# A change to a kernel

A Trainium2 kernel in raw Bass. Each change is traced through the code before it is run; then its result is given, and at the end why.

## The inputs

From the reference program:

~~~python
D_MODEL = 1024
BATCH = 1
SEQ = 256
DEPTH = 2
N_META = 16
ATT_BLOCK = 128
ATT_HEADS = 16
ATT_HEAD_DIM = 64
DN_HEADS = 8
DN_HEAD_DIM = 128
DN_CONV = 4
DN_CHUNK = 64
FFN_DIM = 2816
FFN_CONV = 3
N_ATTN_LAYERS = (DEPTH + 1) // 2
N_DN_LAYERS = DEPTH // 2
ATT_HD = ATT_HEADS * ATT_HEAD_DIM
DN_HD = DN_HEADS * DN_HEAD_DIM
ATT_IN = 4 * ATT_HD + ATT_HEADS
DN_IN = 4 * DN_HD + 2 * DN_HEADS
EPS = 1e-6
NEG = -1e30
N_A = DEPTH // 2
N_B = DEPTH - N_A
H_A = 16
NOPE_A = 64
ROPE_A = 32
V_A = 64
Q_LORA = 768
KV_LORA = 256
WIDTH_A = H_A * V_A
QBLOCK = 128
H_B = 16
HD_B = 64
WIDTH_B = H_B * HD_B
MOBA_BLOCK = 256
MOBA_TOPK = 3
QCHUNK = 8
THETA = 10000.0
LN_EPS = 1e-5
RMS_EPS = 1e-6
ALPHA = (2 * DEPTH) ** 0.25
BETA = (8 * DEPTH) ** (-0.25)
_drawn_inputs = setup_inputs
def setup_inputs(seed=0):
    out = dict(first_inputs(seed))
    for name, value in second_inputs(seed + 1).items():
        if name != "x":
            out[name + "_2"] = value
    return out
def setup_inputs(seed=0):
    import zlib
    import numpy as np
    out = dict(_drawn_inputs(seed))
    spreads = {}
    factors = {'mla_q_norm_2': 8.0, 'mla_kv_norm_2': 8.0}
    for name, (base, spread) in spreads.items():
        noise = np.random.default_rng([zlib.crc32(name.encode()), seed]).standard_normal(out[name].shape)
        drawn = base * np.exp(spread * noise) if base else spread * noise
        out[name] = __import__('jax').numpy.asarray(drawn.astype(out[name].dtype))
    for name, factor in factors.items():
        out[name] = (out[name] * factor).astype(out[name].dtype)
    return out
~~~

## The kernel

This version passes the check below. Parts that the changes do not touch are left out, as marked.

~~~python
from contextlib import ExitStack
import numpy as np
import concourse.bass as bass
from concourse import mybir
F32 = mybir.dt.float32
F32R = mybir.dt.float32r
ALU = mybir.AluOpType
ACT = mybir.ActivationFunctionType
AX = mybir.AxisListType.X
P = 128
D = 1024
KT = D // P
# ... lines 13 to 19 left out
DNH = 8
C = 96
NC = 3
TP = C * NC
PAD = TP - T
SLOTS = 3
LEVELS = 5
# ... lines 27 to 38 left out
def tables():
# ... lines 40 to 76 left out
    lev = [((j // (2 * b) == i // (2 * b)) & (i % (2 * b) < b) & (j % (2 * b) >= b)) * 1.0
           for b in (BASE << n for n in range(LEVELS - 1))]
# ... lines 79 to 134 left out
        before = self.base + self.n
# ... lines 136 to 143 left out
def build(nc, x, table, params, w, out):
# ... lines 145 to 151 left out
    with ctx:
# ... lines 153 to 257 left out
        d_in = put("d_in", [DNH, TP], C)
# ... lines 259 to 296 left out
        dn = {n: sem("dn_" + n) for n in (
            "tap", "conv", "sq", "ssq", "root", "inv", "gate", "bq", "bk", "row", "diff", "kn", "qn", "vt", "vt_out",
            "kk", "qq", "kt", "kt_out", "dec", "erow", "at", "qk", "qd", "raw", "negexp", "fixed", "two", "rows", "bg", "bgt",
            "pair", "clear", "x", "x_out", "dd", "d", "t", "d_in", "ks", "r", "u", "u_out", "o", "o_out", "s_up", "s_new",
# ... lines 301 to 1205 left out
        def ffn_dve(dve, st, f):
            o0 = 0 if f == 0 else META
            def step(u, r):
# ... lines 1209 to 1211 left out
                for back in (1, 2):
                    lo = max(o0, back)
                    for half, y in ((0, g_y), (1, u_y)):
                        ins = nc.vector.scalar_tensor_tensor(y[:, r, lo:T], bank[2 * r + half][:, lo - back:T - back],
                                                             conv_w(f, j, half, 2 - back), y[:, r, lo:T], ALU.mult, ALU.add)
                        if back == 1:
# ... lines 1218 to 1220 left out
                    if back == 1:
# ... lines 1222 to 1254 left out
        def dn_pe(pe):
# ... lines 1256 to 1287 left out
                        spread_decay(0)
                    if d == DNH - 2 and which == 3:
                        pe.wait_ge(dn["bgt_out"], 1)
                    feature(d, which)
                    if d and which < 2:
                        head_sum(d - 1, which)
                    if d == DNH - 2 and which == 0:
                        turn_gates()
            def spread_norm(h):
                if h == 0:
                    pe.wait_ge(dn["inv"], 1)
                    pe.wait_ge(dn["rows"], 3)
                wait(pe, dn["qn"], h)
                wait(pe, dn["kn"], h)
                nc.tensor.matmul(bank[1][:, 0:T], sel_r[:, DNH + h, :], inv_r[:, 0, :], start=True, stop=True).then_inc(dn["bk"], 1)
                nc.tensor.matmul(bank[0][:, 0:T], sel_r[:, h, :], inv_r[:, 0, :], start=True, stop=True).then_inc(dn["bq"], 1)
            def spread_decay(h):
                if h == 0:
                    pe.wait_ge(dn["rows"], 3)
                    pe.wait_ge(dn["fixed"], 2)
                wait(pe, dn["dec"], h)
                gc_of = sum_gc_r[:, 0:C]
                nc.tensor.matmul(bank[5][0:C, 0:TP], gc_of, rows_d[:, h, :], start=True, stop=False)
                for c in range(NC):
                    cc = slice(c * C, (c + 1) * C)
                    nc.tensor.matmul(bank[5][0:C, cc], rows_d[:, h, cc], gc_neg_r[:], start=False, stop=False)
                nc.tensor.matmul(bank[5][0:C, 0:TP], ident_r[:], later_r[:], start=False, stop=True).then_inc(dn["diff"], 1)
                wait(pe, dn["erow"], h)
                nc.tensor.matmul(bank[4][:, 0:TP], sum_gc_r, rows_d[:, h, :], start=True, stop=True).then_inc(dn["row"], 1)
            def turn_values(h):
                wait(pe, dn["vt_out"], h - 1)
                if h == DNH - 1:
                    pe.wait_ge(dn["v_last"], 1)
                for c in range(NC):
                    mm = nc.tensor.transpose(bank[6 + h % 2][0:C, c * P:(c + 1) * P], v_all[:, h, c * C:(c + 1) * C], ident)
                mm.then_inc(dn["vt"], 1)
            def prepare(h):
                pe.wait_ge(dn["kn"], h + 1)
                pe.wait_ge(dn["qn"], h + 1)
                if h == 0:
                    pe.wait_ge(dn["conv"], 3 * DNH)
                    pe.wait_ge(dn["root"], 1)
                wait(pe, dn["at"], h)
                wait(pe, dn["qk"], h)
                for c in range(NC):
                    cc = slice(c * C, (c + 1) * C)
                    mm = nc.tensor.matmul(kq_psum[:, c, 0:2 * C], kn_all[:, h, cc], kq_all[:, h, :, cc], start=True, stop=True)
                mm.then_inc(dn["kk"], 1)
                wait(pe, dn["kt_out"], NC * h)
                for c in range(NC):
                    mm = nc.tensor.transpose(bank[2][0:C, c * P:(c + 1) * P], kn_all[:, h, c * C:(c + 1) * C], ident)
                mm.then_inc(dn["kt"], 1)
            def compact(h):
                pe.wait_ge(dn["pair"], h + 1)
                if h == 0:
                    pe.wait_ge(dn["gate"], DNH)
                for c in range(NC):
                    n = (h * NC + c) * BASE
                    mm = nc.tensor.matmul(bank[3][0:C, n:n + BASE], x_st[:, h % 4, c * C:(c + 1) * C], tb("own_place"),
                                          start=True, stop=True)
                mm.then_inc(dn["block"], 1)
            small_pe(pe, "w_beta_a", bank[3][:, 0:T], 64)
            for d in range(DNH):
                project(d)
            spread_norm(0)
            for h in range(DNH):
                if h + 1 < DNH:
                    spread_norm(h + 1)
                    spread_decay(h + 1)
                prepare(h)
                if h:
                    compact(h - 1)
            pe.wait_ge(dn["kt_out"], NC * DNH)
            pe.wait_ge(dn["at"], DNH)
            pe.wait_ge(dn["qk"], DNH)
            compact(DNH - 1)
            pe.wait_ge(dn["low"], 1)
            pe.wait_ge(dn["from"], 16)
            for k in range(BASE - 1, 0, -1):
                nc.tensor.matmul(bank[ROW_BANK[k - 1]][0:C, 0:DNH * NC * k], row_from[:, (k - 1) * C:k * C],
# ... lines 1368 to 1374 stand in the diff
                    mm = nc.tensor.matmul(left(bank[n % 2][0:C, cc], n // DNH), a_tr[:, n % DNH, cc],
                                          left(d_in[:, n % DNH, cc], n // DNH), start=True, stop=True)
# ... lines 1377 to 1382 stand in the diff
                    mm = nc.tensor.matmul(right(bank[2 + n % 2][0:C, cc], n // DNH), x_slot(n)[:, cc],
                                          right(d_tr[:, n % DNH, cc], n // DNH), start=True, stop=True)
                mm.then_inc(dn["dd"], 1)
            def turn(n):
                pe.wait_ge(dn["d"], n + 1)
                wait(pe, dn["d_in"], n - 1)
                for c in range(NC):
                    cc = slice(c * C, (c + 1) * C)
# ... lines 1391 to 1404 stand in the diff
                pe.wait_ge(dn["osq"], hd + 1)
                if hd == 0:
                    pe.wait_ge(dn["s_new"], 2 * DNH)
                n_t = width(TAIL)
                for g in range(GROUPS):
                    at = TAIL[0] + g * n_t
                    mm = nc.tensor.matmul(bank[6][ROW * g:ROW * (g + 1), 0:n_t], tb("two_of")[:, ROW - hd:2 * ROW - hd],
                                          sq[:, hd % 2, at:at + n_t], start=hd == 0, stop=hd == DNH - 1)
                mm.then_inc(dn["osum"], 1)
            for c in range(NC):
                cc = slice(c * C, (c + 1) * C)
                def first_half(hd):
                    g = c * DNH + hd
                    if c:
                        pe.wait_ge(dn["s_new"], g - DNH + 1)
                        wait(pe, dn["r"], g - 1 - DNH)
                        nc.tensor.matmul(bank[hd % 2][0:C, 0:P], kn_all[:, hd, cc], s_t[:, hd, :], start=True,
                                         stop=True).then_inc(dn["ks"], 1)
                def second_half(hd):
                    g = c * DNH + hd
                    if c:
                        pe.wait_ge(dn["r"], g + 1 - DNH)
                        rhs = r_st[:, hd % 2, :]
                    else:
                        rhs = vb_all[:, hd, 0, :]
                        if hd == 0:
                            pe.wait_ge(dn["d"], LEVELS * DNH)
                            pe.wait_ge(dn["vt_out"], DNH)
                    wait(pe, dn["u_out"], g - 1)
                    nc.tensor.matmul(bank[2 + hd % 2][0:C, 0:P], d_tr[:, hd, cc], rhs, start=True, stop=True).then_inc(dn["u"], 1)
                def third(hd):
                    g = c * DNH + hd
                    pe.wait_ge(dn["u_out"], g + 1)
                    wait(pe, dn["o_out"], g - 1)
                    if c:
                        nc.tensor.matmul(bank[4 + hd % 2][:, 0:C], s_t[:, hd, :], qd_all[:, hd, cc], start=True, stop=False)
                    nc.tensor.matmul(bank[4 + hd % 2][:, 0:C], u_st[:, hd % 2, :], qk_all[:, hd, cc], start=c == 0,
                                     stop=True).then_inc(dn["o"], 1)
                    if c < NC - 1:
                        wait(pe, dn["s_new"], g - 1)
                        nc.tensor.matmul(bank[6 + hd % 2][:, 0:P], kd_all[:, hd, c, :], u_st[:, hd % 2, :], start=True,
                                         stop=True).then_inc(dn["s_up"], 1)
                for hd in range(DNH + (2 if c < NC - 1 else 4)):
                    if hd < DNH:
                        first_half(hd)
                    if 0 <= hd - 1 < DNH:
                        second_half(hd - 1)
                    if 0 <= hd - 2 < DNH:
                        third(hd - 2)
                    if c == NC - 1 and hd >= 4:
                        squares(hd - 4)
            def spread_o(hd):
                n_t, (b0, at) = width(TAIL), O_SPREAD[hd]
                for g in range(GROUPS):
                    r = slice(ROW * g, ROW * (g + 1))
                    mm = nc.tensor.matmul(bank[b0 + g][:, at:at + n_t], tb("row_to")[r, hd * P:(hd + 1) * P], rstd[r, 0:n_t],
                                          start=True, stop=True)
                mm.then_inc(dn["ospread"], 1)
            keep_clock(8)
            pe.wait_ge(dn["oinv"], 1)
            for hd in range(DNH):
                spread_o(hd)
            for k in range(KT - 2):
                pe.wait_ge(dn["olo"], k + 1)
                for j in range(4):
                    out_part(pe, "w_dn_out", "post2", o_op, TAIL, None, False, j, [k])
            pe.wait_ge(dn["olo"], KT)
            for j in range(4):
                out_part(pe, "w_dn_out", "post2", o_op, TAIL, None, False, j, [KT - 2, KT - 1])
            def add(j):
                out_add(pe, "w_dn_out", "post2", TAIL, False, j)
            add(0)
            out_part(pe, "w_dn_out", "post2", o_op, TAIL, None, False, 4, range(KT))
            add(1)
            add(2)
            out_part(pe, "w_dn_out", "post2", o_op, TAIL, None, False, 5, range(KT))
            add(3)
            add(4)
            out_part(pe, "w_dn_out", "post2", o_op, TAIL, None, False, 6, range(KT))
            add(5)
# ... lines 1485 to 1490 left out
        def dn_act(act, st):
# ... lines 1492 to 1603 left out
            for n in range((LEVELS - 1) * DNH):
                act.wait_ge(dn["t"], n + 1)
                src, dst = by_chunk(bank[4 + n % 2][0:C, 0:TP]), by_chunk((d_in if n >= DNH else d_tr)[:, n % DNH, :])
                if n >= DNH:
                    src, dst = lower(src, n // DNH), lower(dst, n // DNH)
                nc.scalar.activation(dst, src, ACT.Copy).then_inc(dn["d_in"], 1)
# ... lines 1610 to 1640 left out
        def dn_dve(dve, st):
# ... lines 1642 to 1646 left out
            def conv(d, which, y):
                dve.wait_ge(dn["tap"], 3 * d + which + 1)
                for back in (1, 2, 3):
                    ins = nc.vector.scalar_tensor_tensor(y[:, d, PAD + back:TP], dn_bank(d, which)[:, 0:T - back],
                                                         dn_conv_w(d, which, 3 - back), y[:, d, PAD + back:TP], ALU.mult, ALU.add)
                    if back < 3:
# ... lines 1653 to 1674 left out
                st.settle()
                st(nc.vector.tensor_scalar(g_pad[bb, PAD:TP], sd_c[bb], neg_a[bb], None, ALU.mult))
                st.settle()
                for c in range(NC):
                    cc = slice(c * C, (c + 1) * C)
                    ins = nc.vector.tensor_tensor_scan(bg[bb, cc], one_row[bb, 0:C], g_pad[bb, cc], 0.0, ALU.mult, ALU.add)
                    st(ins) if c < NC - 1 else ins.then_inc(dn["bg"], 1)
            def two_parts():
                dve.wait_ge(dn["bg"], 2)
                st.settle()
                st(nc.vector.tensor_copy(rows_d[0:64, 0, :], bg[0:64]))
                st.settle()
                st(nc.vector.tensor_copy(bg_two[0:64], rows_d[0:64, 0, :].bitcast(F32)))
                st(nc.vector.tensor_tensor(bg_two[64:128], bg[0:64], rows_d[0:64, 0, :].bitcast(F32), ALU.subtract))
            def own_rows():
                st.settle()
                nc.vector.tensor_tensor(rows_d[:], bg_two[:].unsqueeze(1).to_broadcast([P, DNH, TP]),
                                        tb("own_head").unsqueeze(2).to_broadcast([P, DNH, TP]), ALU.mult).then_inc(dn["rows"], 1)
            def selectors(half):
                rows = slice(DNH * half, DNH * (half + 1))
                nc.vector.tensor_tensor(sel_r[:, rows, :], ones.unsqueeze(1).to_broadcast([P, DNH, P]),
                                        tb("own_half")[:, rows].unsqueeze(2).to_broadcast([P, DNH, P]), ALU.mult).then_inc(dn["rows"], 1)
            def inverses():
                n_t = width(FULL)
                high, both = inv_r[:, 1, 0:n_t], inv_r[:, 1, n_t:2 * n_t]
                dve.wait_ge(dn["root"], 1)
                st(nc.vector.reciprocal(rstd[:, 0:n_t], root[:, 0:n_t]))
                st.settle()
                st(nc.vector.tensor_copy(high, rstd[:, 0:n_t]))
                st.settle()
                st(nc.vector.scalar_tensor_tensor(both, high.bitcast(F32), tb("minus_low"), rstd[:, 0:n_t], ALU.mult, ALU.add))
                st.settle()
                nc.vector.tensor_tensor(grouped(inv_r[:, 0, :]), both.bitcast(F32).unsqueeze(1).to_broadcast([P, GROUPS, n_t]),
                                        tb("own_group").unsqueeze(2).to_broadcast([P, GROUPS, n_t]), ALU.mult).then_inc(dn["inv"], 1)
            def gate_factors():
                dve.wait_ge(dn["eg"], 1)
                st(nc.vector.tensor_scalar(nbz[:], eg_t[:], -1.0, None, ALU.mult))
            def normalise(h):
                dve.wait_ge(dn["bk"], h + 1)
                nc.vector.tensor_tensor(kn_all[:, h, PAD:TP], kn_all[:, h, PAD:TP], bank[1][:, 0:T], ALU.mult).then_inc(dn["kn"], 1)
                dve.wait_ge(dn["bq"], h + 1)
                nc.vector.scalar_tensor_tensor(qd_all[:, h, PAD:TP], qd_all[:, h, PAD:TP], P ** -0.5, bank[0][:, 0:T],
                                               ALU.mult, ALU.mult).then_inc(dn["qn"], 1)
            def prep(h):
                dve.wait_ge(dn["kk"], h + 1)
                dve.wait_ge(dn["dec"], h + 1)
                dve.wait_ge(dn["bgt_out"], 1)
                for c in range(NC):
                    cc = slice(c * C, (c + 1) * C)
                    ins = nc.vector.scalar_tensor_tensor(a_tr[:, h, cc], kq_psum[:, c, 0:C], bg_t[:, c, h:h + 1], dec[:, h % 2, cc],
                                                         ALU.mult, ALU.mult)
                    st(ins) if c < NC - 1 else ins.then_inc(dn["at"], 1)
                dve.wait_ge(dn["erow"], h + 1)
                dve.wait_ge(dn["qn"], h + 1)
                nc.vector.tensor_tensor(qd_all[:, h, :], qd_all[:, h, :], e_row[:, h % 2, :], ALU.mult).then_inc(dn["qd"], 1)
                nc.vector.tensor_tensor(by_chunk(qk_all[:, h, :]), kq_psum[:, :, C:2 * C], by_chunk(dec[:, h % 2, :]), ALU.mult).then_inc(dn["qk"], 1)
            for d in range(DNH):
                project(d)
                if d == 3:
                    gates()
                if d == 4:
                    two_parts()
                if d == 5:
                    own_rows()
                if d in (1, 2):
                    selectors(d - 1)
            normalise(0)
            for h in range(DNH):
                if h + 1 < DNH:
                    normalise(h + 1)
                prep(h)
            st.settle()
            dve.wait_ge(dn["kt_out"], NC * DNH)
            gate_factors()
            dve.wait_ge(dn["unit"], 1)
            inv3, part3 = by_block(inv_b), by_block(part_b)
            for k in range(BASE - 1, 0, -1):
                dve.wait_ge(dn["rows8"], BASE - k)
                row = bank[ROW_BANK[k - 1]][0:C, 0:DNH * NC * k].rearrange("p (n t) -> p n t", t=k)
                st(nc.vector.tensor_tensor(part3[:, :, 0:k], inv3[:, :, k:k + 1].to_broadcast([C, DNH * NC, k]), row, ALU.mult))
# ... lines 1755 to 1765 stand in the diff
                    dve.wait_ge(dn["clear"], lv)
                    wait(dve, dn["dd"], n - DNH - 1)
                    dve.wait_ge(dn["x"], n - DNH + 1)
# ... lines 1769 to 1774 stand in the diff
                    k, lv = n - 2, (n - 2) // DNH
                    dve.wait_ge(dn["dd"], k - DNH + 1)
                    nc.vector.tensor_tensor(upper(by_chunk(d_tr[:, k % DNH, :]), lv), upper(by_chunk(d_tr[:, k % DNH, :]), lv),
                                            upper(by_chunk(bank[2 + k % 2][0:C, 0:TP]), lv), ALU.subtract).then_inc(dn["d"], 1)
            for c in range(NC):
                def residual(hd):
                    g = (c - 1) * DNH + hd
                    dve.wait_ge(dn["ks"], g + 1)
                    dve.wait_ge(dn["u"], c * DNH + hd - 1)
                    dve.wait_ge(dn["vt_out"], DNH)
                    nc.vector.scalar_tensor_tensor(r_st[:, hd % 2, :], bank[hd % 2][0:C, 0:P], nbz[:, c, hd:hd + 1],
                                                   vb_all[:, hd, c, :], ALU.mult, ALU.add).then_inc(dn["r"], 1)
                def state(hd):
                    g = c * DNH + hd
                    dve.wait_ge(dn["s_up"], g + 1)
                    if c == 0:
                        nc.vector.tensor_copy(s_t[:, hd, :], bank[6 + hd % 2][:, 0:P]).then_inc(dn["s_new"], 1)
                    else:
                        nc.vector.scalar_tensor_tensor(s_t[:, hd, :], s_t[:, hd, :], g_last[:, hd, c:c + 1],
                                                       bank[6 + hd % 2][:, 0:P], ALU.mult, ALU.add).then_inc(dn["s_new"], 1)
                def gated(hd):
                    dve.wait_ge(dn["o_out"], 2 * DNH + hd + 1)
                    dve.wait_ge(dn["gates"], 1)
                    nc.vector.tensor_tensor(o_gate[:, hd, TAIL[0]:T], o_raw[:, hd, PAD + TAIL[0]:TP], o_gate[:, hd, TAIL[0]:T],
                                            ALU.mult).then_inc(dn["ot"], 1)
                for hd in range(DNH + (2 if c < NC - 1 else 4)):
                    if hd < DNH and c:
                        residual(hd)
                    if 2 <= hd < DNH + 2 and c < NC - 1:
                        state(hd - 2)
                    if c == NC - 1 and hd >= 4:
                        gated(hd - 4)
            dve.wait_ge(dn["oroot"], 1)
            n_t = width(TAIL)
            nc.vector.reciprocal(rstd[:, 0:n_t], root[:, 0:n_t]).then_inc(dn["oinv"], 1)
            dve.wait_ge(dn["ot"], DNH)
            for hd in range(DNH + 1):
                if hd < DNH:
                    dve.wait_ge(dn["ospread"], DNH if hd else 1)
                    b0, at = O_SPREAD[hd]
                    o_cols = grouped(o_gate[:, hd, TAIL[0]:T])
                    nc.vector.scalar_tensor_tensor(o_cols, o_cols, pr("o_gain"), banks[:, b0:b0 + 4, at:at + n_t],
                                                   ALU.mult, ALU.mult).then_inc(dn["onorm"], 1)
                if hd:
                    dve.wait_ge(dn["ohi"], hd)
                    nc.vector.tensor_tensor(o_lo[:, hd - 1, TAIL[0]:T], o_gate[:, hd - 1, TAIL[0]:T],
                                            o_hi[:, hd - 1, TAIL[0]:T].bitcast(F32), ALU.subtract).then_inc(dn["olo"], 1)
            out_dve(dve, "w_dn_out")
        def left(ap, lv):
            b = BASE << (lv - 1)
            return ap[:, 0:b] if C % (2 * b) else ap.rearrange("p (n a b) -> p n a b", a=2, b=b)[:, :, 0, :]
        def right(ap, lv):
            b = BASE << (lv - 1)
            return ap[:, b:min(2 * b, C)] if C % (2 * b) else ap.rearrange("p (n a b) -> p n a b", a=2, b=b)[:, :, 1, :]
        def by_block(ap):
# ... lines 1830 to 1835 stand in the diff
            b = BASE << (lv - 1)
            if C % (2 * b):
                return ap[:, :, 0:b] if which == 0 else ap[:, :, b:min(2 * b, C)]
            return ap.rearrange("p c (n a b) -> p c n a b", a=2, b=b)[:, :, :, which, :]
        def lower(ap, lv):
            return half_of(ap, lv, 0)
        def upper(ap, lv):
            return half_of(ap, lv, 1)
        def dn_pool(pool):
            pool.wait_ge(chunk_used, chunk("w_dn", DNH - 1, 3) + 1)
            nc.gpsimd.tensor_copy(by_block(inv_b), tb("own_place").unsqueeze(1).to_broadcast([C, DNH * NC, BASE])).then_inc(dn["unit"], 1)
            for n in range(DNH):
                pool.wait_ge(dn["at"], n + 1)
                if n >= 4:
                    pool.wait_ge(dn["block"], n - 3)
                split = "p (c b t) -> p c b t"
                blocks_of = tb("own_block").unsqueeze(1).unsqueeze(3).to_broadcast([C, NC, C // BASE, BASE])
                nc.gpsimd.tensor_tensor(x_st[:, n % 4, :].rearrange(split, c=NC, t=BASE), a_tr[:, n, :].rearrange(split, c=NC, t=BASE),
                                        blocks_of, ALU.mult).then_inc(dn["pair"], 1)
            for lv in range(1, LEVELS):
                pool.wait_ge(dn["block"], DNH)
                if lv >= 3:
                    pool.wait_ge(dn["dd"], (lv - 2) * DNH)
                half = lv % 2 * 2
                nc.gpsimd.memset(x_st[:, half:half + 2, :], 0.0).then_inc(dn["clear"], 1)
        def latent_pe(pe):
            c0, c1 = META, T
            two_products(pe, "w_latent", (bank[0][:, c0:c1], bank[1][:, c0:c1]), (c0, c1), X_BASE["post3"])
            lat_sum(pe, 0)
            for j in range(2, KT):
                pe.wait_ge(sq_ready, sq0["lat_q"] + j - 1)
                weights_here(pe, "w_latent", j // 4, j % 4)
                for k in range(KT):
                    if j == KT - 1 and k == KT // 2:
                        spread_pe(pe, "lat_q")
                    mm = product(bank[j % 2][:, c0:c1], j % 4, k * P, x_op, k, (c0, c1), k == 0, k == KT - 1)
                mm.then_inc(chunk_used, 1)
                lat_sum(pe, j - 1)
            lat_sum(pe, KT - 1)
            small_pe(pe, "w_k_rope", bank[3][:, c0:c1], P)
            pe.wait_ge(lat_t, QL)
            spread_pe(pe, "lat_kv")
            pe.wait_ge(kr_seen, 1)
            nc.tensor.matmul(bank[3][:, c0:c1], tb("rot32"), kr_raw[:], start=True, stop=True).then_inc(kr_rot, 1)
        def lat_sum(pe, j):
            if j < QL:
                sum_tile(pe, "lat_q", j, QL, (META, T), where=7)
            else:
                sum_tile(pe, "lat_kv", j - QL, KVL, (META, T), where=2)
        z_lat = sem("z_lat")
        def latent_act(act, st):
            c0, c1 = META, T
            x_split_act(act, h, (c0, c1), X_BASE["post3"], (h_ready, 3 * KT))
            split = out_splits(act, split_hi, "w_latent")
            def tile(j):
                act.wait_ge(chunk_used, out_tile_done("w_latent", j))
                nc.scalar.activation(m[:, j, c0:c1], bank[j % 2][:, c0:c1], ACT.Copy).then_inc(z_lat, 1)
                name, jj = ("lat_q", j) if j < QL else ("lat_kv", j - QL)
                square(act, bank[j % 2][:, c0:c1], name, jj, (c0, c1))
                split(j)
            def high(j):
                act.wait_ge(lat_t, j + 1)
                nc.scalar.activation(lat_op[0][:, j, c0:c1], m[:, j, c0:c1], ACT.Copy).then_inc(lat_hi_ready, 1)
            for j in range(QL + 1):
                if j == QL - 1:
                    prime(act, "lat_q")
                tile(j)
            rms_root(act, "lat_q", QL * P, (c0, c1), root)
            tile(KT - 1)
            for j in range(QL):
                high(j)
            rms_root(act, "lat_kv", KVL * P, (c0, c1), root2, where=2)
            act.wait_ge(chunk_used, chunk("w_k_rope", 0, 3) + 1)
            nc.scalar.activation(kr_raw[:], bank[3][:, c0:c1], ACT.Copy).then_inc(kr_seen, 1)
            small_splits(act, split_hi, "w_k_rope")
            for j in range(QL, KT):
                high(j)
        def latent_dve(dve, st):
            c0, c1 = META, T
            split = out_splits(dve, split_lo, "w_latent")
# ... lines 1916 to 2171 left out
~~~

## The check

Each version is built for the chip and then run in the instruction-level simulator with its race detector on. The run must end, and the outputs must be finite and agree with the reference within bounds. A version can fail by a data race, a semaphore race, a deadlock, NaN or inf, wrong values, a read of memory that it has not written, or a refusal by the build. The simulator fills memory that was never written with NaN and refuses most reads of bytes that still belong to an earlier tile. The race detector takes semaphore waits and drains, with what follows from them, as order. Queue order serves between TensorE's matmuls and transposes, except in the row-tile case below; on another engine it does not order a compute instruction's write after an earlier compute instruction's read, whatever the distance. It also counts as data races, when nothing orders them, two engines on one PSUM bank and 32-partition quadrant, reads included; two matmuls from different row tiles of one tiling mode into one bank and quadrant; and two Pool instructions in which different Q7 cores both read or both write the same 16 partitions, the cores being counted from each operand's start partition. A wait on an engine's compute instruction covers its earlier compute instructions. Most reads of SBUF or PSUM bytes last written under another tensor's name are refused, padding included.

## Change 1, to the kernel above

~~~diff
--- before.py
+++ after.py
@@ -1368,7 +1368,10 @@
                                  by_block(low)[:, :, 0:k], start=True, stop=True).then_inc(dn["rows8"], 1)
             keep_clock(30, 3)
             def x_of(n):
-                pe.wait_ge(dn["d_in"], n - DNH + 1)
+                if n < 2 * DNH:
+                    pe.wait_ge(dn["d"], n - DNH + 1)
+                else:
+                    pe.wait_ge(dn["d_in"], n - DNH + 1)
                 wait(pe, dn["x_out"], n - DNH - 1)
                 for c in range(NC):
                     cc = slice(c * C, (c + 1) * C)
@@ -1377,6 +1380,7 @@
                 mm.then_inc(dn["x"], 1)
             def update(n):
                 pe.wait_ge(dn["x_out"], n - DNH + 1)
+                pe.wait_ge(dn["d_in"], min(n - DNH + 1, DNH))
                 pe.wait_ge(dn["d"], n - 1)
                 for c in range(NC):
                     cc = slice(c * C, (c + 1) * C)
@@ -1391,14 +1395,16 @@
                     src = d_in if n < DNH else d_tr
                     mm = nc.tensor.transpose(bank[4 + n % 2][0:C, cc], src[:, n % DNH, cc], ident[0:C, 0:C])
                 mm.then_inc(dn["t"], 1)
-            for n in range(LEVELS * DNH + 4):
-                if DNH <= n < LEVELS * DNH:
+            for n in range(DNH, LEVELS * DNH + 4):
+                if n < DNH + DNH // 2:
+                    turn(2 * (n - DNH))
+                    turn(2 * (n - DNH) + 1)
+                if n < LEVELS * DNH:
                     x_of(n)
                 if DNH <= n - 2 < LEVELS * DNH:
                     update(n - 2)
-                back = n - (0 if n < DNH else 3)
-                if n < DNH or DNH <= back < (LEVELS - 1) * DNH:
-                    turn(back)
+                if DNH <= n - 3 < (LEVELS - 1) * DNH:
+                    turn(n - 3)
                 if turn_at(n) is not None:
                     turn_values(turn_at(n))
             def squares(hd):
@@ -1755,11 +1761,13 @@
                 st.settle()
                 st(nc.vector.tensor_tensor(inv3[:, :, 0:k], inv3[:, :, 0:k], part3[:, :, 0:k], ALU.subtract))
                 st.settle()
-            for n in range(DNH):
+            def expand(n):
                 full = d_in[:, n, :].rearrange("p (c b t) -> p c b t", c=NC, t=BASE)
                 own = inv3[:, n * NC:(n + 1) * NC, :].unsqueeze(2).to_broadcast([C, NC, C // BASE, BASE])
                 blocks_of = tb("own_block").unsqueeze(1).unsqueeze(3).to_broadcast([C, NC, C // BASE, BASE])
                 nc.vector.tensor_tensor(full, own, blocks_of, ALU.mult).then_inc(dn["d"], 1)
+            for n in range(EXPAND_AT[0]):
+                expand(n)
             for n in range(DNH, LEVELS * DNH + 2):
                 if n < LEVELS * DNH:
                     lv = n // DNH
@@ -1769,6 +1777,8 @@
                     masks = tb("levels")[:, (lv - 1) * C:lv * C].unsqueeze(1).to_broadcast([C, NC, C])
                     nc.vector.tensor_tensor(lower(by_chunk(x_slot(n)), lv), lower(by_chunk(bank[n % 2][0:C, 0:TP]), lv),
                                             lower(masks, lv), ALU.mult).then_inc(dn["x_out"], 1)
+                for k in range(expanded(n), expanded(n + 1)):
+                    expand(k)
                 if n - DNH in SPLIT_AT:
                     split_lo(dve, "w_dn_out", 0, 2 + SPLIT_AT.index(n - DNH))
                 if n > DNH + 1:
@@ -1830,6 +1840,9 @@
             return ap.rearrange("p (n t) -> p n t", t=BASE)
         def by_chunk(ap):
             return ap.rearrange("p (c t) -> p c t", c=NC)
+        EXPAND_AT = (3, 4, 6, 8)
+        def expanded(n):
+            return EXPAND_AT[min(n - DNH, len(EXPAND_AT) - 1)]
         def x_slot(n):
             return x_st[:, n // DNH % 2 * 2 + n % 2, :]
         def half_of(ap, lv, which):
~~~

### Trace

**Step 1, the diff.**
- Hunk 1: for n < 16, `x_of(n)` waits on `dn["d"]` (DVE) instead of `dn["d_in"]` (ACT). It touches d_in, a_tr and banks 0/1.
- Hunk 2: `update(n)` gains a wait `d_in >= min(n-7, 8)`. It touches x_st, d_tr and banks 2/3.
- Hunk 3: the PE loop starts at 8. Turns 0..7 go in pairs at n = 8..11, and later turns stay at n-3. Banks are 4/5. The `turn_at` calls for n < 8 disappear.
- Hunks 4 and 5: DVE issues expands 0..2 before its loop and 3..7 inside it.
- Hunk 6: `EXPAND_AT` and `expanded`.

**Step 2, order of the `d` increments.** The waits on `d` assume expands first, then subtracts in order of k. `expanded(8)=3`, `expanded(9)=4`, `expanded(10)=6`, `expanded(11)=8`, and later values stay at 8. So DVE n=8 issues expand 3, n=9 issues 4 and 5, and n=10 issues 6 and 7. The first subtract is at n=10 (`if n > DNH + 1`), after that iteration's expands. It therefore raises `d` to 9, and subtract k raises it to k+1. No expand is repeated or skipped.

**Step 3, does x_of see its data?** x_of(8) reads d_in slot 0, written by expand 0, and `d >= 1` covers it. x_of(11) reads slot 3 under `d >= 4`, and x_of(15) reads slot 7 under `d >= 8`. At level 1 ACT has not rewritten d_in before the read: ACT's write of slot n%8 follows `t >= n+1`, which PE raises in turn(n), after x_of(n). From n=16 the old wait stands, and d_in count n-7 is the evacuation of turn(n-8), which wrote the lower half in question.

**Step 4, did the dropped d_in wait guard anything else?** The old wait also put x_of(8) after all earlier ACT work. What could ACT still be reading in banks 0/1? The last printed fills there are `spread_norm` and possibly the rows8 products. DVE reads both, in `normalise` and in the `row` operand. Those reads precede expand 0, and a wait on an engine's compute instruction covers its earlier compute instructions, so `d >= 1` orders them. Bank 2's key transposes were evacuated under `kt_out >= NC * DNH`. The reader of the compact product in bank 3 is in lines left out. PE does wait for `low`, and update still waits on d_in before banks 2/3. The missing ACT order exposes no printed access.

**Step 5, d_tr for update.** update(8) streams d_tr slot 0, which ACT writes for turn(0). The wait is `d_in >= 1`. update(15) needs turn(7)'s evacuation and waits for 8. For update(16), min gives 8, which suffices because all eight full writes are done, and the upper part changed by subtract(8) is covered by `d >= 15`. At level 1 DVE's subtract reads and writes d_tr. It waits `dd >= k-7`, whose increment follows PE's d_in wait, so ACT's write is ordered before it.

**Step 6, first trips by hand for deadlock.**
- PE 8: turn(0) wants d 1, turn(1) wants d 2, and x_of(8) wants d 1. All are met by the three leading expands. x becomes 1.
- DVE 8: x >= 1 is met; x_out becomes 1; expand 3 makes d 4.
- PE 9: turn(2) wants d 3 and d_in 1; turn(3) wants d 4 and d_in 2. ACT supplies d_in from t alone. x_of(9) makes x 2.
- DVE 9: x_out 2; expands 4 and 5 make d 6.
- PE 10: turn(4) wants d 5 and turn(5) wants d 6. x_of(10) wants d 3 and x_out 1 and makes x 3. update(8) wants x_out 1, d_in 1 and d 7.
- DVE 10: x 3 is met by x_of(10), issued ahead of update(8). Expands 6 and 7 make d 8, which frees update(8). Subtract 8 then finds dd 1 and makes d 9.
- PE 11: turn(6) wants d 7, turn(7) d 8, x_of(11) x_out 2, update(9) d 8 and d_in 2. turn(8) wants d 9 and d_in 7.

The tight place, update(8) wanting 7, is met inside DVE's same trip.

**Step 7, middle and end.** At n=20, x_of(20) wants d_in 13, raised by turn(12), issued at PE n=15. update(18) wants d 17, and subtract 16 sits in DVE n=18. At n=34, turn(31) is the last. update(39) falls at n=41. The turn total is 8+24 = 32, matching ACT's `range((LEVELS - 1) * DNH)`. turn(7) precedes turn(8) at n=11, so t counts keep their meaning.

**Step 8, PSUM reuse.** turn(n) writes bank 4+n%2 after `d_in >= n-1`, the evacuation of turn(n-2). For the pair turn(0), turn(1) the banks differ. turn(2) waits for 1. x_of(n) waits `x_out >= n-9`, the reader of x_of(n-2). update(n) waits `d >= n-1`, the subtract of n-2. By the Trainium skill's PSUM page two engines on one bank and quadrant collide, reads included. Each reuse here has its reader's completion first.

**Step 9, is a `turn_values` call lost with n < 8?** `turn_at` is left out. turn_values(h) for h >= 2 needs `vt_out >= h-1`. PSUM readers are only ACT and DVE, and the DVE code from its row loop to `residual` raises no vt_out. The printed lines of ACT's t loop raise none either, so ACT's vt copies stand before that loop, in lines left out of it, or after it. If they stood before, old turn(2) at n=2, wanting d_in 1, would stop PE with at most two turn_values issued, and the passing version would hang. So they stand in lines left out of the loop or after it. Whether any h lies below 8, the printed lines do not show. A loss there would hang, though a late placement is much likelier.

**Step 10, expands moved late.** Expand k reads inv3, finished and settled by the last `st.settle()` of the row loop. Between them DVE writes x_slot and possibly the split_lo destination, neither printed as inv_b. Expand k writes d_in slot k, while PE at that time reads lower-numbered slots only. Pool clears x_st alone. Operands are unchanged in shape and memory.

**Step 11, names and Pool.** `EXPAND_AT` and `expanded` are defined beside `x_slot` and `by_chunk`, which dn_dve already resolves at call time. Pool's clears for lv 3 and 4 wait on dd, whose count is unchanged. x_slot reuse still waits `dd >= n-9`, the update of n-2.

**Step 12, weighing.** No race or cycle appears on printed lines. The riskiest new access is update(8) reading ACT's d_tr while x_of no longer waits for ACT. The line `pe.wait_ge(dn["d_in"], min(n - DNH + 1, DNH))` closes it. What remains is the unseen `turn_at` and any hidden waiter or alias of inv_b. The forecast is a pass.

Verdict before the run: it passes the check (chance of passing: 89 in 100).

### Result

The version deadlocked.

~~~text
DeadlockException: Deadlock detected!
simulate(): machine quiescent with 23 timeline(s) still parked — deadlock:
  Core 0: PE waits for DVE, DVE waits for PE.
  The program has branches, so an instruction said to be still to come may never run.
  Core 0: PE is stuck at I-3497 (Matmult, kernel.py:1387): dn_d (Sem205) is 6 and must be >= 7. DVE I-10571 (TensorTensor, kernel.py:1768) would add 1, but comes
~~~

## Trying a fix

PE stands at the first matmul of `update(8)`, whose `pe.wait_ge(dn["d"], n - 1)` wants 7 while `dn_d` is 6. The missing increment is expand 6; the message is cut before naming DVE's wait. `EXPAND_AT` gives six expands through DVE n=9 and leaves 6 and 7 to the end of n=10. That trip first runs `wait(dve, dn["dd"], n - DNH - 1)`, wanting dd 1, which only `update(8)` raises. The trace's step 6 checked x there and left out dd. The setting line is `EXPAND_AT = (3, 4, 6, 8)`. A repair can issue expand 6 before DVE n=10. Its table is the right place: the dd wait protects x_st, and the d wait keeps its order for the banks. Expand 7 already precedes DVE n=11, so `update(9)` needs nothing.

~~~diff
--- before.py
+++ after.py
@@ -1841,5 +1841,5 @@
         def by_chunk(ap):
             return ap.rearrange("p (c t) -> p c t", c=NC)
-        EXPAND_AT = (3, 4, 6, 8)
+        EXPAND_AT = (3, 4, 7, 8)
         def expanded(n):
             return EXPAND_AT[min(n - DNH, len(EXPAND_AT) - 1)]
~~~

DVE n=9 now issues expands 4, 5 and 6, so `update(8)` finds d 7 and raises dd to 1. DVE n=10 then passes, issues expand 7 and subtract 8, and d reaches 9. That serves turn(7), `update(9)` and turn(8) at PE n=11; later trips return to the old counts. No total or space changes. The left risk is a race hidden by the deadlock, or the unseen `turn_at`; a pass is likely. Chance of passing: 89 in 100.

The patched version passed the check.

The run confirms that the cycle is gone and the check passes; the patched version was not run on a chip. The patch cures the fault, giving up only expand 6's later place. "the d wait keeps its order for the banks" holds for subtracts only from `update(10)` on: the `d >= 7` of `update(8)` and the `d >= 8` of `update(9)` count only expands, none reading a bank. Issuing each trip's expands above its `dd` wait is another place, not run.

## Why change 1 failed

The rule is the code's own semaphore arithmetic: a wait can be met only if the increments it counts do not themselves stand behind it. The Trainium skill's page on debugging hangs lists unsatisfiable semaphore waits as a cause of hangs, so a chip would hang too (not run). Before the change all eight expands preceded the DVE loop, so `d` reached 8 without any `dd`.

The trace in hindsight. Step 6 went wrong. For trip 10 it wrote "DVE 10: x 3 is met by x_of(10), issued ahead of update(8). Expands 6 and 7 make d 8, which frees update(8)." It checked only the `x` wait and left out the printed line just above it, `wait(dve, dn["dd"], n - DNH - 1)`.

The place was even marked as tight, then closed with "is met inside DVE's same trip". Step 11 cited the same wait, "x_slot reuse still waits `dd >= n-9`", as a guard for the slot, and never put n=10 into it against PE's position. Writing every wait of DVE trip 10 beside those of `update(8)` would have shown the cycle. Step 12's "No race or cycle appears on printed lines" is false for the same reason.

The patched version differs in one entry of `EXPAND_AT`, so the table had to be checked against the `dd` wait as well as against the order of the `d` increments in step 2.

To carry over. When producers are moved from ahead of a loop into its trips, list every wait that now stands before each moved increment. Then check that none needs, directly or through further waits, an instruction whose own wait counts that increment, including old waits that could always be met before the move.
